# Reordering the start of the mixer: first weight load, memory-norm statistics, rotation angles and the first two SSM drives

A Trainium2 kernel in raw Bass, reviewed for correctness before it was run.

## The reference

~~~python
import math
import jax, jax.numpy as jnp
from jax import lax
import numpy as np
D_MODEL = 1024
BATCH = 1
SEQ = 256
DEPTH = 1
ATT_WIDTH = D_MODEL // 2
ATT_HEAD_DIM = 64
ATT_HEADS = ATT_WIDTH // ATT_HEAD_DIM
MOBA_BLOCK = 256
MOBA_TOPK = 3
MOBA_QCHUNK = 64
SSM_WIDTH = D_MODEL // 2
SSM_GROUP = 16
SSM_GROUPS = SSM_WIDTH // SSM_GROUP
SSM_STATE = 64
IN_WIDTH = 3 * ATT_WIDTH + SSM_WIDTH + 2 * D_MODEL
MEM_LEN = 256
XATTN_HEADS = 4
XATTN_HEAD_DIM = D_MODEL // 8
XATTN_WIDTH = XATTN_HEADS * XATTN_HEAD_DIM
N_EXPERTS = 32
EXPERT_TOPK = 4
D_FF = D_MODEL
SWIGLU_LIMIT = 7.0
SWIGLU_ALPHA = 1.702
MOE_BLOCK = 256
RMS_EPS = 1e-6
NEG_INF = -1e30
kernel_name = "hybrid_moba_s5_xattn_moe_layer"
def rmsnorm(x, g):
    xf = x.astype(jnp.float32)
    y = xf * lax.rsqrt(jnp.mean(xf * xf, axis=-1, keepdims=True) + RMS_EPS)
    return (y * g.astype(jnp.float32)).astype(x.dtype)
def moba_attention(q, k, v):
    B, H, S, Dh = q.shape
    nb = -(-S // MOBA_BLOCK)
    sp = nb * MOBA_BLOCK
    pad = ((0, 0), (0, 0), (0, sp - S), (0, 0))
    q, k, v = jnp.pad(q, pad), jnp.pad(k, pad), jnp.pad(v, pad)
    kb = k.reshape(B, H, nb, MOBA_BLOCK, Dh)
    vb = v.reshape(B, H, nb, MOBA_BLOCK, Dh)
    kmean = jnp.mean(kb.astype(jnp.float32), axis=3)
    topk = min(MOBA_TOPK, nb)
    nc = sp // MOBA_QCHUNK
    qc = q.reshape(B, H, nc, MOBA_QCHUNK, Dh).transpose(2, 0, 1, 3, 4)
    scale = Dh ** -0.5
    gather_blocks = jax.vmap(jax.vmap(lambda blocks, idx: blocks[idx]))
    def chunk(args):
        qi, ci = args
        qf = qi.astype(jnp.float32)
        start = ci * MOBA_QCHUNK
        own = start // MOBA_BLOCK
        qpos = start + jnp.arange(MOBA_QCHUNK)
        gate = jnp.einsum('bhqd,bhnd->bhqn', qf, kmean)
        gate = jnp.where(jnp.arange(nb) < own, gate, NEG_INF)
        _, sel = lax.top_k(gate, topk)
        valid = sel < own
        ks = gather_blocks(kb, sel)
        vs = gather_blocks(vb, sel)
        s_sel = jnp.einsum('bhqd,bhqkjd->bhqkj', qf, ks.astype(jnp.float32)) * scale
        s_sel = jnp.where(valid[..., None], s_sel, NEG_INF).reshape(B, H, MOBA_QCHUNK, topk * MOBA_BLOCK)
        k_own = lax.dynamic_index_in_dim(kb, own, axis=2, keepdims=False)
        v_own = lax.dynamic_index_in_dim(vb, own, axis=2, keepdims=False)
        s_own = jnp.einsum('bhqd,bhjd->bhqj', qf, k_own.astype(jnp.float32)) * scale
        kpos = own * MOBA_BLOCK + jnp.arange(MOBA_BLOCK)
        s_own = jnp.where(kpos[None, :] <= qpos[:, None], s_own, NEG_INF)
        p = jax.nn.softmax(jnp.concatenate([s_sel, s_own], axis=-1), axis=-1)
        p_sel = p[..., :topk * MOBA_BLOCK].reshape(B, H, MOBA_QCHUNK, topk, MOBA_BLOCK)
        p_own = p[..., topk * MOBA_BLOCK:]
        out = (jnp.einsum('bhqkj,bhqkjd->bhqd', p_sel, vs.astype(jnp.float32))
               + jnp.einsum('bhqj,bhjd->bhqd', p_own, v_own.astype(jnp.float32)))
        return out.astype(q.dtype)
    outs = lax.map(chunk, (qc, jnp.arange(nc)))
    return outs.transpose(1, 2, 0, 3, 4).reshape(B, H, sp, Dh)[:, :, :S]
def s5_ssm(u, a_re, a_im, log_dt, b_re, b_im, c_re, c_im, d_skip):
    B, S, G, C = u.shape
    uf = u.astype(jnp.float32)
    lam = lax.complex(jnp.minimum(a_re.astype(jnp.float32), -1e-4), a_im.astype(jnp.float32))
    dt = jnp.exp(log_dt.astype(jnp.float32))[:, None]
    lam_bar = jnp.exp(lam * dt)
    b_c = lax.complex(b_re.astype(jnp.float32), b_im.astype(jnp.float32))
    c_c = lax.complex(c_re.astype(jnp.float32), c_im.astype(jnp.float32))
    b_bar = ((lam_bar - 1.0) / lam)[..., None] * b_c
    bu = jnp.einsum('gpc,bsgc->sbgp', b_bar, uf.astype(jnp.complex64))
    a = jnp.broadcast_to(lam_bar[None, None], (S, 1, G, SSM_STATE))
    def combine(left, right):
        a1, b1 = left
        a2, b2 = right
        return a1 * a2, a2 * b1 + b2
    _, xs = lax.associative_scan(combine, (a, bu), axis=0)
    y = jnp.einsum('gcp,sbgp->bsgc', c_c, xs).real + d_skip.astype(jnp.float32) * uf
    return y.astype(u.dtype)
def hybrid_mixer(h, g, w_in, a_re, a_im, log_dt, b_re, b_im, c_re, c_im, d_skip,
                 w_glu, w_proj_a, w_out):
    B, S, _ = h.shape
    n = rmsnorm(h, g)
    z = n @ w_in
    splits = [ATT_WIDTH, 2 * ATT_WIDTH, 3 * ATT_WIDTH, 3 * ATT_WIDTH + SSM_WIDTH,
              3 * ATT_WIDTH + SSM_WIDTH + D_MODEL]
    q, k, v, u, ga, gb = jnp.split(z, splits, axis=-1)
    to_heads = lambda t: t.reshape(B, S, ATT_HEADS, ATT_HEAD_DIM).transpose(0, 2, 1, 3)
    ya = moba_attention(to_heads(q), to_heads(k), to_heads(v))
    ya = ya.transpose(0, 2, 1, 3).reshape(B, S, ATT_WIDTH) @ w_proj_a
    yb = s5_ssm(u.reshape(B, S, SSM_GROUPS, SSM_GROUP), a_re, a_im, log_dt,
                b_re, b_im, c_re, c_im, d_skip).reshape(B, S, SSM_WIDTH)
    zb = jax.nn.gelu(yb) @ w_glu
    yb = zb[..., :D_MODEL] * jax.nn.sigmoid(zb[..., D_MODEL:])
    merged = jax.nn.sigmoid(ga) * ya + jax.nn.sigmoid(gb) * yb
    return merged @ w_out
def cross_attention(h, mem, g, g_mem, w_xq, w_xkv, w_xo):
    B, S, _ = h.shape
    M = mem.shape[1]
    n = rmsnorm(h, g)
    mn = rmsnorm(mem, g_mem)
    q = (n @ w_xq).reshape(B, S, XATTN_HEADS, XATTN_HEAD_DIM)
    kv = mn @ w_xkv
    k = kv[..., :XATTN_WIDTH].reshape(B, M, XATTN_HEADS, XATTN_HEAD_DIM)
    v = kv[..., XATTN_WIDTH:].reshape(B, M, XATTN_HEADS, XATTN_HEAD_DIM)
    s = jnp.einsum('bshd,bmhd->bhsm', q, k).astype(jnp.float32) * (XATTN_HEAD_DIM ** -0.5)
    p = jax.nn.softmax(s, axis=-1).astype(v.dtype)
    o = jnp.einsum('bhsm,bmhd->bshd', p, v).reshape(B, S, XATTN_WIDTH)
    return o @ w_xo
def moe_ffn(x2, w_router, b_router, w_gu, b_gu, w_dn, b_dn):
    T, D = x2.shape
    logits = (x2 @ w_router + b_router).astype(jnp.float32)
    top_v, top_i = lax.top_k(logits, EXPERT_TOPK)
    gates = jax.nn.softmax(top_v, axis=-1)
    N = T * EXPERT_TOPK
    e_flat = top_i.reshape(N)
    order = jnp.argsort(e_flat)
    e_sorted = e_flat[order]
    tok_sorted = order // EXPERT_TOPK
    gate_sorted = gates.reshape(N)[order]
    counts = jnp.bincount(e_flat, length=N_EXPERTS)
    starts = jnp.cumsum(counts) - counts
    padded = ((counts + MOE_BLOCK - 1) // MOE_BLOCK) * MOE_BLOCK
    pends = jnp.cumsum(padded)
    pstarts = pends - padded
    dest = pstarts[e_sorted] + jnp.arange(N) - starts[e_sorted]
    nblk = -(-N // MOE_BLOCK) + N_EXPERTS
    buf = jnp.zeros((nblk * MOE_BLOCK, D), x2.dtype).at[dest].set(x2[tok_sorted])
    blk_expert = jnp.clip(jnp.searchsorted(pends, jnp.arange(nblk) * MOE_BLOCK, side='right'),
                          0, N_EXPERTS - 1)
    def expert_block(args):
        xb, e = args
        gu = xb @ w_gu[e] + b_gu[e]
        gate = jnp.minimum(gu[:, :D_FF], SWIGLU_LIMIT)
        up = jnp.clip(gu[:, D_FF:], -SWIGLU_LIMIT, SWIGLU_LIMIT)
        hid = (up + 1.0) * gate * jax.nn.sigmoid(SWIGLU_ALPHA * gate)
        return hid @ w_dn[e] + b_dn[e]
    out = lax.map(expert_block, (buf.reshape(nblk, MOE_BLOCK, D), blk_expert)).reshape(nblk * MOE_BLOCK, D)
    y = out[dest] * gate_sorted.astype(out.dtype)[:, None]
    return jax.ops.segment_sum(y, tok_sorted, num_segments=T)
def setup_inputs(seed: int = 0) -> dict:
    key = jax.random.key(seed)
    ks = jax.random.split(key, 32)
    L = DEPTH
    f32 = jnp.float32
    nrm = lambda k, shape, scale: jax.random.normal(k, shape, f32) * scale
    gain = lambda k, shape: 1.0 + 0.02 * jax.random.normal(k, shape, f32)
    return {
        "x": nrm(ks[0], (BATCH, SEQ, D_MODEL), 1.0),
        "mem": nrm(ks[1], (BATCH, MEM_LEN, D_MODEL), 1.0),
        "g_mix": gain(ks[2], (L, D_MODEL)),
        "w_in": nrm(ks[3], (L, D_MODEL, IN_WIDTH), D_MODEL ** -0.5),
        "a_re": -0.5 + nrm(ks[4], (L, SSM_GROUPS, SSM_STATE), 0.01),
        "a_im": math.pi * jnp.arange(SSM_STATE, dtype=f32)[None, None, :]
                + nrm(ks[5], (L, SSM_GROUPS, SSM_STATE), 0.01),
        "log_dt": jax.random.uniform(ks[6], (L, SSM_GROUPS), f32, math.log(1e-3), math.log(1e-1)),
        "b_re": nrm(ks[7], (L, SSM_GROUPS, SSM_STATE, SSM_GROUP), (2 * SSM_GROUP) ** -0.5),
        "b_im": nrm(ks[8], (L, SSM_GROUPS, SSM_STATE, SSM_GROUP), (2 * SSM_GROUP) ** -0.5),
        "c_re": nrm(ks[9], (L, SSM_GROUPS, SSM_GROUP, SSM_STATE), (2 * SSM_STATE) ** -0.5),
        "c_im": nrm(ks[10], (L, SSM_GROUPS, SSM_GROUP, SSM_STATE), (2 * SSM_STATE) ** -0.5),
        "d_skip": nrm(ks[11], (L, SSM_GROUPS, SSM_GROUP), 1.0),
        "w_glu": nrm(ks[12], (L, SSM_WIDTH, 2 * D_MODEL), SSM_WIDTH ** -0.5),
        "w_proj_a": nrm(ks[13], (L, ATT_WIDTH, D_MODEL), ATT_WIDTH ** -0.5),
        "w_out": nrm(ks[14], (L, D_MODEL, D_MODEL), D_MODEL ** -0.5),
        "g_xattn": gain(ks[15], (L, D_MODEL)),
        "g_mem": gain(ks[16], (L, D_MODEL)),
        "w_xq": nrm(ks[17], (L, D_MODEL, XATTN_WIDTH), D_MODEL ** -0.5),
        "w_xkv": nrm(ks[18], (L, D_MODEL, 2 * XATTN_WIDTH), D_MODEL ** -0.5),
        "w_xo": nrm(ks[19], (L, XATTN_WIDTH, D_MODEL), XATTN_WIDTH ** -0.5),
        "g_moe": gain(ks[20], (L, D_MODEL)),
        "w_router": nrm(ks[21], (L, D_MODEL, N_EXPERTS), D_MODEL ** -0.5),
        "b_router": nrm(ks[22], (L, N_EXPERTS), 0.01),
        "w_gu": nrm(ks[23], (L, N_EXPERTS, D_MODEL, 2 * D_FF), D_MODEL ** -0.5),
        "b_gu": nrm(ks[24], (L, N_EXPERTS, 2 * D_FF), 0.01),
        "w_dn": nrm(ks[25], (L, N_EXPERTS, D_FF, D_MODEL), D_FF ** -0.5),
        "b_dn": nrm(ks[26], (L, N_EXPERTS, D_MODEL), 0.01),
        "g_final": gain(ks[27], (D_MODEL,)),
    }
def reference(x, mem, g_mix, w_in, a_re, a_im, log_dt, b_re, b_im, c_re, c_im, d_skip,
              w_glu, w_proj_a, w_out, g_xattn, g_mem, w_xq, w_xkv, w_xo,
              g_moe, w_router, b_router, w_gu, b_gu, w_dn, b_dn, g_final):
    h = x
    for l in range(DEPTH):
        h = h + hybrid_mixer(h, g_mix[l], w_in[l], a_re[l], a_im[l], log_dt[l], b_re[l], b_im[l],
                             c_re[l], c_im[l], d_skip[l], w_glu[l], w_proj_a[l], w_out[l])
        h = h + cross_attention(h, mem, g_xattn[l], g_mem[l], w_xq[l], w_xkv[l], w_xo[l])
        n = rmsnorm(h, g_moe[l]).reshape(-1, D_MODEL)
        h = h + moe_ffn(n, w_router[l], b_router[l], w_gu[l], b_gu[l], w_dn[l], b_dn[l]).reshape(h.shape)
    return rmsnorm(h, g_final)
_drawn_inputs = setup_inputs
def setup_inputs(seed=0):
    import zlib
    import numpy as np
    out = dict(_drawn_inputs(seed))
    spreads = {}
    factors = {'g_mix': 2.851,
     'a_re': 64.0,
     'c_im': 4.448,
     'g_xattn': 8.0,
     'g_mem': 4.612,
     'b_gu': 44.001,
     'b_dn': 50.538,
     'g_final': 9.724,
     'g_moe': 5.639,
     'b_router': 8.0}
    for name, (base, spread) in spreads.items():
        noise = np.random.default_rng([zlib.crc32(name.encode()), seed]).standard_normal(out[name].shape)
        drawn = base * np.exp(spread * noise) if base else spread * noise
        out[name] = __import__('jax').numpy.asarray(drawn.astype(out[name].dtype))
    for name, factor in factors.items():
        out[name] = (out[name] * factor).astype(out[name].dtype)
    return out
~~~

## The kernel before

This version passed the check below.

Parts that the change does not touch are left out, as marked.

~~~python
from contextlib import ExitStack
import concourse.bass as bass
from concourse import mybir
F32 = mybir.dt.float32
BF16 = mybir.dt.bfloat16
I32 = mybir.dt.int32
U32 = mybir.dt.uint32
ALU = mybir.AluOpType
ACT = mybir.ActivationFunctionType
AX = mybir.AxisListType.X
P = 128
D = 1024
S = 256
TT = S // P
KD = D // P
HEADS, DH = 8, 64
XH, XDH = 4, 128
G, NS, GC = 32, 64, 16
PAIRS = G // 2
QG = 4
E, TOPK, FF = 32, 4, 1024
SLOTS = 64
ROUNDS = S // SLOTS
AHEAD = 16
HALF = 512
EPS = 1e-6
NEG = -1e30
LIMIT, ALPHA = 7.0, 1.702
ROUND = 12582912.0
TWO_PI = 6.2831850
OFF = 16384.0
FW = 6
SLOT = 2048
STEPS = PAIRS + 2
MM = 4
R_ARE, R_LDT, R_DSK, R_AIM, R_GAIN = 0, 32, 48, 64, 80
N_ROWS = R_GAIN + 4 * KD
# ... lines 38 to 55 left out
def units():
    def tiles(name, t):
        return [((name, t, kq), "dve") for kq in range(2)]
    out = tiles("nT", 0) + [(("rows",), "dve")] + tiles("nT", 1)
    out += [(("u", c), "act") for c in range(4)] + [(("q", c), "act") for c in range(4)]
    out += [(("Bd", 0), "dve"), (("Bd", 1), "dve"), (("C", 0), "dve"), (("C", 1), "dve")]
    out += [(("k", c), "act") for c in range(4)] + [(("v", hf, t), "act") for hf in range(2) for t in range(TT)]
    for j in range(STEPS):
# ... lines 64 to 88 left out
def build_layer(nc, x, mem, g_mix, w_in, a_re, a_im, log_dt, b_re, b_im, c_re, c_im, d_skip, w_glu, w_proj_a,
# ... lines 90 to 99 left out
    with ExitStack() as ctx:
        sem_names = {}
        def sem(name):
            sem_names[name] = ctx.enter_context(nc.semaphore(name))
# ... lines 104 to 107 left out
        arena = ctx.enter_context(nc.sbuf_tensor("arena", [P, total], F32))
# ... lines 109 to 135 left out
        a0 += 3072
        Bd = at(a0, 1024).rearrange("p (w q m) -> p w q m", w=2, q=QG)
        a0 += 1024
        assert a0 <= ring0 + 24576
# ... lines 140 to 151 left out
        xn_base = take(TT * D)
        xn = at(xn_base, TT * D).rearrange("p (t n) -> p t n", t=TT)
        xpT = at(xn_base, 2048).rearrange("p (b m s) -> p b m s", b=4, m=TT)
        nT_base = take(KD * S)
        nT = at(nT_base, KD * S).rearrange("p (k s) -> p k s", k=KD)
        attnT = at(take(4 * S), 4 * S).rearrange("p (c s) -> p c s", c=4)
        kx_base = take(4 * S)
# ... lines 159 to 162 left out
        mergedT = at(merged_base, KD * S).rearrange("p (k s) -> p k s", k=KD)
        junk = at(merged_base, TT * D).rearrange("p (t n) -> p t n", t=TT)
        n2T = at(merged_base, KD * S).rearrange("p (k s) -> p k s", k=KD)
        xp = at(merged_base, 2048).rearrange("p (b t s) -> p b t s", b=4, t=TT)
# ... lines 167 to 196 left out
        topi = ctx.enter_context(nc.sbuf_tensor("topi", [P, TT, 8], U32))
        topf = at(take(16), 16).rearrange("p (t e) -> p t e", t=TT)
        brt = at(take(E), E)
        rounds_i = ctx.enter_context(nc.sbuf_tensor("rounds_i", [P, 1], I32))
# ... lines 201 to 213 left out
        GT = moe(S)
# ... lines 215 to 220 left out
        psum = ctx.enter_context(nc.psum_tensor("psum", [P, 8, HALF], F32))
        BU, Y, DN = 4, 6, 7
        own_bank = {("logits", 0): BU, ("logits", 1): BU + 1, ("pos",): DN, ("GT",): BU}
        x_in = [sem(f"x_in{t}") for t in range(TT)]
        mem_in, rows_in, b_in, c_in = sem("mem_in"), sem("rows_in"), sem("b_in"), sem("c_in")
        w_in_s = [sem(f"weights_in{s}") for s in range(FW)]
        router_in, gfin_in = sem("router_in"), sem("gfin_in")
# ... lines 228 to 230 left out
        rows_used = sem("rows_used")
        mm = sem("mm")
        unit_read = {"dve": sem("dve_read"), "act": sem("act_read")}
        sq = sem("sq")
# ... lines 235 to 264 left out
        def ready(eng, u):
            eng.wait_ge(mm, number[u] + 1)
        def evacuated(eng, u):
            eng.wait_ge(unit_read[reader[u]], rank[u] + 1)
        def later_rounds(eng, body):
# ... lines 270 to 277 left out
                sp.wait_ge(gu_used, (i - 2) * KD + k + 1)
                sp.dma_start(gu_slots[b][k], w_gu[0].rearrange("e (k p) n -> (e k) p n", p=P)
                             [bass.ds(e * KD + k, 1)].rearrange("a p n -> p (a n)")).then_inc(gu_in[b][k], 16)
        def dn_loads(sp, i, e):
            for k in range(FF // P):
                sp.wait_ge(dn_used, (i - 1) * (FF // P) + k + 1)
                sp.dma_start(dn_ring[k], w_dn[0].rearrange("e (k p) n -> (e k) p n", p=P)
                             [bass.ds(e * (FF // P) + k, 1)].rearrange("a p n -> p (a n)")).then_inc(dn_in[k], 16)
        def rest_of_loads(sp, first):
            with sp.Fori(0, E // 2 - 1) as e2:
                for b in range(2):
                    e = e2 * 2 + b
                    gu_loads(sp, first + e + 2, e + 2, b)
                    dn_loads(sp, first + e + 1, e + 1)
            dn_loads(sp, first + E - 1, E - 1)
        @block.sync
        def _(sp):
            for t in range(TT):
                sp.dma_start(h[:, t, :], x[0, t * P:(t + 1) * P, :]).then_inc(x_in[t], 16)
            def load(n):
                name, cut, c = order[n]
                if n >= FW:
                    if last_user[n - FW] is None:
                        sp.wait_ge(rows_used, last_user[:n - FW + 1].count(None))
                    else:
                        ready(sp, last_user[n - FW])
                w, dst = weights[name], front[n % FW]
                if cut == "rows":
                    sp.dma_start(dst.rearrange("p (k n) -> p k n", k=2),
                                 w.rearrange("(k p) n -> p k n", p=P)[:, c:c + 2, :]).then_inc(w_in_s[n % FW], 16)
                else:
                    k = 8 if cut == "cols" else 4
                    sp.dma_start(dst.rearrange("p (k n) -> p k n", k=k),
                                 w.rearrange("(k p) n -> p k n", p=P)[:, :, c:c + SLOT // k]).then_inc(w_in_s[n % FW], 16)
            load(0)
            sp.wait_ge(cleared, 1)
            for r, src in ((R_ARE, a_re[0].rearrange("(j two) p -> j two p", two=2)),
                           (R_AIM, a_im[0].rearrange("(j two) p -> j two p", two=2))):
                sp.dma_start(rows[r:r + PAIRS, :].rearrange("j (two p) -> j two p", two=2), src).then_inc(rows_in, 16)
            sp.dma_start(ldt[R_LDT:R_LDT + PAIRS, :], log_dt[0].rearrange("(j two) -> j two", two=2)).then_inc(rows_in, 16)
            for i, g in enumerate((g_mix, g_xattn, g_mem, g_moe)):
                sp.dma_start(rows[R_GAIN + i * KD:R_GAIN + (i + 1) * KD, :], g[0].rearrange("(k p) -> k p", p=P)).then_inc(rows_in, 16)
            sp.dma_start(rows[R_DSK:R_DSK + QG, :].rearrange("q (g c) -> q g c", c=GC),
                          d_skip[0].rearrange("(q g) c -> q g c", q=QG)).then_inc(rows_in, 16)
            load(1)
            sp.wait_ge(cleared, 3)
            for w, b in enumerate((b_re, b_im)):
                for two in range(2):
                    sp.dma_start(b_raw[two * NS:(two + 1) * NS, w, :, two * GC:(two + 1) * GC],
                                 b[0].rearrange("(j two) p c -> two p j c", two=2)[two]).then_inc(b_in, 16)
            for w, c in enumerate((c_re, c_im)):
                for dup in range(2):
                    sp.dma_start(c_raw[:, w, :, dup * NS:(dup + 1) * NS],
                                 c[0].rearrange("(q g) c p -> (g c) q p", q=QG)).then_inc(c_in, 16)
            for n in range(2, FW):
                load(n)
            ready(sp, ("nT", 1, 1))
            for t in range(TT):
                sp.dma_start(xn[:, t, :], mem[0, t * P:(t + 1) * P, :]).then_inc(mem_in, 16)
            for n in range(FW, len(order)):
                load(n)
            sp.wait_ge(merged_s, KD)
            for part in range(3):
                sp.dma_start(bgu_raw[part * E:(part + 1) * E, :], b_gu[0]).then_inc(bgu_in, 16)
            for k in range(KD):
                sp.dma_start(gu_even[k], w_gu[0, 0, k * P:(k + 1) * P, :]).then_inc(gu_in[0][k], 16)
            for k in range(FF // P):
                sp.dma_start(dn_ring[k], w_dn[0, 0, k * P:(k + 1) * P, :]).then_inc(dn_in[k], 16)
            sp.dma_start(router, w_router[0].rearrange("(k p) e -> p k e", p=P)).then_inc(router_in, 16)
            sp.dma_start(bdn[0:E, :], b_dn[0]).then_inc(router_in, 16)
            sp.dma_start(brt[0:1, :], b_router).then_inc(router_in, 16)
            for k, place in enumerate(gu_odd):
                if k == 0:
                    ready(sp, ("xq", 3))
                elif k == 2:
                    sp.wait_ge(bgu_s, 1)
                elif k == 3:
                    ready(sp, ("xo", TT - 1, 1))
                elif k == 6:
# ... lines 357 to 374 left out
        def _(pool):
# ... lines 376 to 402 left out
            for j in range(PAIRS):
# ... lines 404 to 407 left out
                else:
                    evacuated(pool, ("C", 1))
                for w in range(2):
                    last = gp.tensor_tensor(prod[:, j % 4, w], state[:, j % 2],
# ... lines 412 to 418 left out
            pool.wait_ge(gu_used, KD + 1)
            pool.dma_start(gfin, g_final.partition_broadcast(P)).then_inc(gfin_in, 16)
            root(5)
        @block.scalar
        def _(act):
            sa = nc.scalar
            def squares(t, src, scratch):
                sa.activation(scratch, src, ACT.Square, accum_out=stat[:, t:t + 1]).then_inc(sq, 1)
            act.wait_ge(cleared, 2)
            sa.activation(stat[:, 42:43], stat[:, 43:44], ACT.Square)
            for t in range(TT):
                act.wait_ge(x_in[t], 16)
                squares(t, h[:, t, :], junk[:, t, :])
            def evacuate(u, dst, scale=1.0, func=ACT.Copy, part=slice(0, P)):
                ready(act, u)
                sa.activation(dst, psum[part, bank_of(u), 0:dst.free_size()], func, scale=scale).then_inc(unit_read["act"], 1)
            act.wait_ge(par_s, 1)
            sa.activation(par[:, 3], cols[:, R_LDT:R_LDT + 16], ACT.Tanh, scale=1.0 / 16).then_inc(apar_s, 1)
            act.wait_ge(par_s, 2)
            sa.activation(par[:, 5], par[:, 4], ACT.Tanh, scale=0.5).then_inc(apar_s, 1)
            act.wait_ge(par_s, 3)
            for w in range(2):
                last = sa.activation(par[:, 8 + w], par[:, 6 + w], ACT.Sin, scale=TWO_PI)
            sa.activation(par[:, 10], par[:, 13], ACT.Sin, scale=TWO_PI / 2).then_inc(apar_s, 1)
            def turn(g):
                act.wait_ge(ang_s, g + 1)
                t = turns[:, 4 * g:4 * g + 4].rearrange("p j c s -> p (j c s)")
                sa.activation(t, t, ACT.Sin, scale=TWO_PI).then_inc(turn_s, 1)
            for c in range(4):
                evacuate(("u", c), uT[:, c, :])
            for c in range(4):
                evacuate(("q", c), qT[:, c, :])
            for c in range(4):
                evacuate(("k", c), kT[:, c, :])
            for hf in range(2):
                for t in range(TT):
                    evacuate(("v", hf, t), v_sb[:, t, hf * 256:(hf + 1) * 256])
                turn(hf)
            act.wait_ge(mem_in, 32)
            for t in range(TT):
                squares(t, xn[:, t, :], junk[:, t, :])
            turn(2)
            turn(3)
            def exps(hd):
                act.wait_ge(smax_s, hd + 1)
                b = sc[:, hd % 2]
                sa.activation(b[:, 0:P], b[:, 0:P], ACT.Exp, bias=stat[:, 12:13] if hd % 2 == 0 else stat[:, 14:15],
                              accum_out=stat[:, 16 + 2 * (hd % 2):17 + 2 * (hd % 2)])
                sa.activation(b[:, P:384], b[:, P:384], ACT.Exp, bias=stat[:, 13:14] if hd % 2 == 0 else stat[:, 15:16],
                              accum_out=stat[:, 17 + 2 * (hd % 2):18 + 2 * (hd % 2)]).then_inc(exp_s, 1)
            def gelu_square(q):
                act.wait_ge(gl1, q + 1)
                sa.activation(gtmp, yskip, ACT.Square).then_inc(gl2, 1)
            def gelu_tanh(q):
                act.wait_ge(gl3, q + 1)
                sa.activation(gtmp, gtmp, ACT.Tanh, scale=0.7978845608028654).then_inc(gl2, 1)
            for j in range(STEPS):
                if j % 2 == 0 and j < PAIRS:
                    exps(j // 2)
                if j % 2 == 0 and j >= 2:
                    hd = j // 2 - 1
                    if hd:
                        ready(act, ("O", hd - 1))
                    evacuate(("T", hd), scT)
                if j % 2 == 1 and j >= 3:
                    hd = (j - 3) // 2
                    part = slice(DH * (hd % 2), DH * (hd % 2) + DH)
                    evacuate(("O", hd), attnT[part, hd // 2, :], part=part)
                if j < PAIRS:
                    evacuate(("z", j), gates[:, j, :], scale=0.5, func=ACT.Tanh)
                if j % 4 == 1 and 5 <= j < PAIRS:
                    gelu_square((j - 5) // 4)
                if j % 4 == 2 and 5 <= j < PAIRS:
                    gelu_tanh((j - 6) // 4)
            gelu_square(3)
            gelu_tanh(3)
# ... lines 495 to 498 left out
            for t in range(TT):
                evacuated(act, ("out", t, 1))
                squares(t, h[:, t, :], xn[:, t, :])
            for c in range(4):
                evacuate(("xk", c), kxT[:, c, :])
# ... lines 504 to 523 left out
            for t in range(TT):
                evacuated(act, ("xo", t, 1))
                squares(t, h[:, t, :], xn[:, t, :])
            for t in range(TT):
                act.wait_ge(rt1, t + 1)
# ... lines 529 to 570 left out
            for t in range(TT):
                act.wait_ge(acc_s, t + 1)
                squares(t, psum[:, 2 * t:2 * t + 2, :].rearrange("p b n -> p (b n)"), xn[:, t, :])
        @block.vector
        def _(dve):
# ... lines 576 to 581 left out
            def normalise(n, t, src):
                dve.wait_ge(rstd_s, 2 * n + t - 1)
                ve.tensor_scalar(xn[:, t, :], src[:, t, :], stat[:, 4 + t:5 + t], None, ALU.mult).then_inc(xn_s, 1)
            def transposed(name, g, t, dst):
                for kq in range(2):
# ... lines 587 to 601 left out
            fence()
            transposed("nT", 0, 0, nT)
            fence().then_inc(read, 1)
            are, dt, lre, frac = par[:, 0], par[:, 1], par[:, 4], par[:, 2]
            ve.tensor_scalar(are, cols[:, R_ARE:R_ARE + 16], -1e-4, None, ALU.min).then_inc(par_s, 1)
            transposed("nT", 0, 1, nT)
            dve.wait_ge(apar_s, 1)
            def one_over_ratio(dst, t, tmp):
# ... lines 610 to 689 left out
            fence()
            reduce(turn_b, turn_b, big)
            for c, add in ((0, 0.25), (1, 0.0)):
                reduce(turn_a[:, :, c, :], ta, big, add)
            fence()
            def angles(g):
                js = slice(4 * g, 4 * g + 4)
                four = turns[:, js].rearrange("p j c s -> p (j c s)")
                for c in range(2):
                    ve.tensor_tensor(turns[:, js, c, :].rearrange("p j (a b) -> p j a b", a=16),
                                     turn_a[:, js, c, :].unsqueeze(3).broadcast_to((P, 4, 16, 16)),
                                     turn_b[:, js, :].unsqueeze(2).broadcast_to((P, 4, 16, 16)), ALU.add)
                fence()
                ve.tensor_scalar(whole, four, ROUND, ROUND, ALU.add, ALU.subtract)
                fence()
                ve.tensor_tensor(four, four, whole, ALU.subtract).then_inc(ang_s, 1)
            angles(0)
            for w in range(2):
                u = ("Bd", w)
                ready(dve, u)
                ve.tensor_copy(Bd[:, w], psum[:, bank_of(u), :].rearrange("p (q m) -> p q m", q=QG)).then_inc(read, 1)
            for w in range(2):
                u = ("C", w)
                ready(dve, u)
                for two in range(2):
                    sl = slice(two * NS, (two + 1) * NS)
                    src = psum[sl, bank_of(u), :].rearrange("p (j m) -> p j m", j=PAIRS)[:, :, two * GC:(two + 1) * GC]
                    dst = Ct[sl, :, :, two * GC:(two + 1) * GC]
                    if w == 0:
                        ve.tensor_copy(dst[:, 0], src)
                        last = ve.tensor_scalar(dst[:, 1], src, -1.0, None, ALU.mult)
                    else:
                        last = ve.tensor_scalar(dst[:, 2], src, -1.0, None, ALU.mult)
                last.then_inc(read, 1)
            for g in range(1, 4):
                angles(g)
            for t in range(TT):
                mean_square(2, t)
            for t in range(TT):
                normalise(2, t, xn)
            def scan(j):
                bank = BU + j % 2
                dve.wait_ge(bu_s, j + 1)
                dve.wait_ge(turn_s, j // 4 + 1)
                bu = psum[:, bank, :].rearrange("p (c s) -> p c s", c=2)
                ve.tensor_tensor(m_cos, bu, turns[:, j, 0, :].unsqueeze(1).broadcast_to((P, 2, S)), ALU.mult)
                ve.tensor_tensor(m_sin, bu, turns[:, j, 1, :].unsqueeze(1).broadcast_to((P, 2, S)), ALU.mult).then_inc(bu_read, 1)
                fence()
                ve.tensor_tensor(drive[:, 0], m_cos[:, 0], m_sin[:, 1], ALU.add)
                ve.tensor_tensor(drive[:, 1], m_cos[:, 1], m_sin[:, 0], ALU.subtract)
                fence()
                if j >= 2:
                    dve.wait_ge(prod_s, j - 1)
                for c in range(2):
                    last = ve.tensor_tensor_scan(state[:, j % 2, c], decay[:, j:j + 1].broadcast_to((P, S)), drive[:, c],
                                                 0.0, ALU.mult, ALU.add)
                last.then_inc(state_s, 1)
            def softmax_head(hd):
                u = ("S", hd)
                ready(dve, u)
                b = sc[:, hd % 2]
                if hd >= 2:
                    dve.wait_ge(mm, number[("T", hd - 2)] + 1)
                ve.scalar_tensor_tensor(b, psum[:, bank_of(u), 0:384], DH ** -0.5, mask, ALU.mult, ALU.add).then_inc(read, 1)
                fence()
                o = 12 + 2 * (hd % 2)
                ve.reduce_max(stat[:, 8:9], b[:, 0:P], AX)
                ve.reduce_max(stat[:, 9:10], b[:, P:384], AX)
                fence()
                ve.tensor_scalar(stat[:, o:o + 2], stat[:, 8:10], -1.0, None, ALU.mult).then_inc(smax_s, 1)
            def normalise_head(hd):
                dve.wait_ge(exp_s, hd + 1)
                b = sc[:, hd % 2]
                o = 16 + 2 * (hd % 2)
                ve.reciprocal(stat[:, 10:12], stat[:, o:o + 2])
# ... lines 765 to 781 left out
            for j in range(STEPS):
# ... lines 783 to 795 left out
                if j == PAIRS:
                    for t in range(TT):
                        transposed("memT", 2, t, nT)
            for c in range(KD):
                if c == 4:
# ... lines 801 to 804 left out
                ready(dve, u)
                evacuated(dve, ("z", PAIRS - 1))
                ve.scalar_tensor_tensor(gates[:, c, :], gates[:, c, :], 1.0, psum[:, bank_of(u), 0:S],
                                        ALU.add, ALU.mult).then_inc(read, 1)
            for c in range(KD):
                u = ("zb", c)
                evacuated(dve, ("zg", c))
                fence()
                ve.scalar_tensor_tensor(yskip, sc[:, c % 2, 0:S], 1.0, psum[:, bank_of(u), 0:S],
# ... lines 814 to 839 left out
            for hd in range(XH):
                evacuated(dve, ("XS", hd))
                ve.reciprocal(xstat[:, 24 + 2 * hd:26 + 2 * hd], xstat[:, 16 + 2 * hd:18 + 2 * hd])
                fence()
# ... lines 844 to 856 left out
            last.then_inc(bgu_s, 1)
            residual_norm("xo", 4, ("n3T", 3, 0, nT))
            transposed("n3T", 3, 1, nT)
            for part in range(3):
                rs = slice(part * E, (part + 1) * E)
# ... lines 862 to 963 left out
        def _(pe):
            te = nc.tensor
            done_blocks = [0]
            def open_unit(u):
                if number[u] >= MM:
                    evacuated(pe, plan[number[u] - MM][0])
                return psum[:, bank_of(u), :]
            def transposes(name, n_norm, t):
                for kq in range(2):
                    ps = open_unit((name, t, kq))
                    pe.wait_ge(xn_s, 2 * n_norm + t - 1)
                    for k in range(4):
                        last = te.transpose(ps[:, k * P:(k + 1) * P], xn[:, t, (4 * kq + k) * P:(4 * kq + k + 1) * P], ident)
                    last.then_inc(mm, 1)
            def next_block():
                n = done_blocks[0]
                done_blocks[0] += 1
                arrived(pe, n)
                return front[n % FW]
            def column_unit(u, w, c, rhs, kn):
                ps = open_unit(u)
                for k in range(kn):
                    last = te.matmul(ps[:, 0:S], w[:, k, c * P:(c + 1) * P], rhs[:, k, :], start=(k == 0), stop=(k == kn - 1))
                last.then_inc(mm, 1)
            pe.wait_ge(consts, 1)
            transposes("nT", 1, 0)
            ps = open_unit(("rows",))
            pe.wait_ge(ldt_rows, 1)
            te.transpose(ps[:, 0:N_ROWS], rows[0:N_ROWS, :], ident[0:N_ROWS, 0:N_ROWS]).then_inc(mm, 1)
            transposes("nT", 1, 1)
            def parameters():
                for w in range(2):
                    ps = open_unit(("Bd", w))
                    pe.wait_ge(bbar_s, 1)
                    for q in range(QG):
                        last = te.transpose(ps[:, q * P:(q + 1) * P], b_bar[:, w, 4 * q:4 * q + 4, :].rearrange("p j c -> p (j c)"), ident)
                    last.then_inc(mm, 1)
                for w in range(2):
                    ps = open_unit(("C", w))
                    pe.wait_ge(c_in, 64)
                    for q in range(QG):
                        last = te.transpose(ps[:, q * P:(q + 1) * P], c_raw[:, w, q, :], ident)
                    last.then_inc(mm, 1)
            evacuated(pe, ("nT", 1, 1))
            for name in ("u", "q", "k"):
                for hf in range(2):
                    w = next_block().rearrange("p (k n) -> p k n", k=KD)
                    for c in range(2):
                        column_unit((name, 2 * hf + c), w, c, nT, KD)
                if name == "q":
                    parameters()
            for hf in range(2):
                w = next_block().rearrange("p (k n) -> p k n", k=KD)
                for t in range(TT):
                    u = ("v", hf, t)
                    ps = open_unit(u)
                    for k in range(KD):
                        last = te.matmul(ps[:, 0:256], nT[:, k, t * P:(t + 1) * P], w[:, k, :], start=(k == 0), stop=(k == KD - 1))
                    last.then_inc(mm, 1)
            evacuated(pe, ("Bd", 1))
            def drive_in(j):
                if j >= 2:
                    pe.wait_ge(bu_read, j - 1)
                if j % 4 == 0:
                    evacuated(pe, ("u", j // 4))
                o = 32 * (j % 4)
                for w in range(2):
                    last = te.matmul(psum[:, BU + j % 2, w * S:(w + 1) * S], Bd[o:o + 32, w, j // 4, :],
                                     uT[o:o + 32, j // 4, :], start=True, stop=True)
                last.then_inc(bu_s, 1)
            def y_out(q):
                pe.wait_ge(prod_s, 4 * (q + 1))
                if q == 0:
                    evacuated(pe, ("C", 1))
                else:
                    pe.wait_ge(gl1, q)
                for n, (w, m, c) in enumerate(((0, 0, 0), (2, 0, 1), (1, 1, 1), (2, 1, 0))):
                    for jj in range(4):
                        last = te.matmul(psum[32 * jj:32 * jj + 32, Y, 0:S], Ct[:, w, 4 * q + jj, :], prod[:, jj, m, c, :],
                                         start=(n == 0), stop=(n == 3))
                last.then_inc(y_s, 1)
            def scores(hd):
                ps = open_unit(("S", hd))
                o, c = DH * (hd % 2), hd // 2
                if hd % 2 == 0:
                    evacuated(pe, ("k", c))
                te.matmul(ps[:, 0:P], qT[o:o + DH, c, 0:P], kT[o:o + DH, c, 0:P], start=True, stop=True)
                te.matmul(ps[:, P:384], qT[o:o + DH, c, P:S], kT[o:o + DH, c, :], start=True, stop=True).then_inc(mm, 1)
            def probs_T(hd):
                ps = open_unit(("T", hd))
                pe.wait_ge(prob_s, hd + 1)
                b = sc[:, hd % 2]
                for n in range(3):
                    last = te.transpose(ps[:, n * P:(n + 1) * P], b[:, n * P:(n + 1) * P], ident)
                last.then_inc(mm, 1)
            def weighted(hd):
                open_unit(("O", hd))
                evacuated(pe, ("T", hd))
                evacuated(pe, ("v", 1, 1))
                o = DH * (hd % 2)
                ps = psum[o:o + DH, bank_of(("O", hd)), :]
                te.matmul(ps[:, 0:S], v_sb[:, 0, hd * DH:(hd + 1) * DH], scT[:, 0:S], start=True, stop=False)
                te.matmul(ps[:, P:S], v_sb[:, 1, hd * DH:(hd + 1) * DH], scT[:, S:384], start=False, stop=True).then_inc(mm, 1)
            for j in range(STEPS):
                if j < PAIRS:
                    drive_in(j)
                if j % 2 == 0 and j < PAIRS:
                    scores(j // 2)
                if j % 2 == 0 and j >= 2:
                    probs_T(j // 2 - 1)
                if j % 2 == 1 and j >= 3:
                    weighted((j - 3) // 2)
                if j < PAIRS:
                    if j % 2 == 0:
                        w = next_block().rearrange("p (k n) -> p k n", k=KD)
                    column_unit(("z", j), w, j % 2, nT, KD)
                if j == PAIRS:
                    for t in range(TT):
                        transposes("memT", 2, t)
                if j % 4 == 0 and 4 <= j < PAIRS:
                    y_out((j - 4) // 4)
            evacuated(pe, ("O", HEADS - 1))
            for hf in range(2):
                w = next_block().rearrange("p (k n) -> p k n", k=4)
                for c in range(4):
                    column_unit(("ya", 4 * hf + c), w, c, attnT, 4)
                if hf == 0:
                    y_out(3)
            pe.wait_ge(gelu_s, 4)
            for hf in range(2):
                wa = next_block().rearrange("p (k n) -> p k n", k=4)
                wb = next_block().rearrange("p (k n) -> p k n", k=4)
                for c in range(4):
                    column_unit(("zb", 4 * hf + c), wa, c, geluT, 4)
                    column_unit(("zg", 4 * hf + c), wb, c, geluT, 4)
            def rows_out(name, src, blocks, source_ready):
                ws = [next_block().rearrange("p (k n) -> p k n", k=2) for _ in range(blocks)]
                for t in range(TT):
                    for hf in range(2):
                        open_unit((name, t, hf))
                    for k in range(2 * blocks):
                        source_ready(k)
                        for hf in range(2):
# ... lines 1107 to 1109 left out
                            if k == 2 * blocks - 1:
                                last.then_inc(mm, 1)
                        if t == TT - 1 and k % 2 == 1 and k < 2 * blocks - 1:
                            last.then_inc(rows_used, 1)
            rows_out("out", mergedT, 4, lambda k: pe.wait_ge(merged_s, k + 1))
            transposes("n2T", 3, 0)
            for hf in range(2):
                w = next_block().rearrange("p (k n) -> p k n", k=KD)
                for c in range(2):
                    if hf == c == 0:
                        evacuated(pe, ("memT", 1, 1))
                    column_unit(("xk", 2 * hf + c), w, c, nT, KD)
            transposes("n2T", 3, 1)
            evacuated(pe, ("n2T", 1, 1))
            for hf in range(2):
                w = next_block().rearrange("p (k n) -> p k n", k=KD)
                for c in range(2):
                    column_unit(("xq", 2 * hf + c), w, c, n2T, KD)
            for hd in range(XH):
                ps = open_unit(("XS", hd))
                evacuated(pe, ("xq", hd))
                for t in range(TT):
                    last = te.matmul(ps[:, t * S:(t + 1) * S], attnT[:, hd, t * P:(t + 1) * P], kxT[:, hd, :], start=True, stop=True)
                last.then_inc(mm, 1)
            for hf in range(2):
                w = next_block().rearrange("p (k n) -> p k n", k=KD)
                for t in range(TT):
                    ps = open_unit(("xv", hf, t))
                    for k in range(KD):
                        last = te.matmul(ps[:, 0:256], nT[:, k, t * P:(t + 1) * P], w[:, k, :], start=(k == 0), stop=(k == KD - 1))
                    last.then_inc(mm, 1)
            def xprobs_T(hd):
                ps = open_unit(("XT", hd))
                pe.wait_ge(xprob_s, hd + 1)
                for m in range(TT):
                    for t in range(TT):
                        last = te.transpose(ps[:, m * S + t * P:m * S + (t + 1) * P], xp[:, hd, t, m * P:(m + 1) * P], ident)
                last.then_inc(mm, 1)
            xprobs_T(0)
            for hd in range(XH):
                if hd + 1 < XH:
                    xprobs_T(hd + 1)
                ps = open_unit(("XO", hd))
                evacuated(pe, ("XT", hd))
                for m in range(TT):
                    last = te.matmul(ps[:, 0:S], vx[:, m, hd * XDH:(hd + 1) * XDH], xpT[:, hd, m, :], start=(m == 0), stop=(m == 1))
                last.then_inc(mm, 1)
            rows_out("xo", attnT, 2, lambda k: evacuated(pe, ("XO", k)))
            for t in range(TT):
                transposes("n3T", 4, t)
                ps = open_unit(("logits", t))
                pe.wait_ge(router_in, 48)
                evacuated(pe, ("n3T", t, 1))
                for k in range(KD):
                    te.matmul(ps[:, 0:E], nT[:, k, t * P:(t + 1) * P], router[:, k, :], start=(k == 0), stop=False)
                te.matmul(ps[:, 0:E], ones[0:1, 0:P], brt[0:1, :], start=False, stop=True).then_inc(mm, 1)
            def open_sum(t):
                for hf in range(2):
                    last = te.matmul(psum[:, 2 * t + hf, :], ident, h[:, t, hf * HALF:(hf + 1) * HALF], start=True, stop=False)
                last.then_inc(opened, 1)
            open_sum(0)
            ps = open_unit(("pos",))
            pe.wait_ge(chosen_s, TT)
            te.matmul(ps[:, 0:E], tri, chosen[:, 0, :], start=True, stop=True)
            te.matmul(ps[:, E:2 * E], ones, chosen[:, 0, :], start=True, stop=False)
            te.matmul(ps[:, E:2 * E], tri, chosen[:, 1, :], start=False, stop=True)
            te.matmul(ps[:, 2 * E:3 * E], ones, chosen[:, 0, :], start=True, stop=False)
            te.matmul(ps[:, 2 * E:3 * E], ones, chosen[:, 1, :], start=False, stop=True).then_inc(mm, 1)
            ps = open_unit(("GT",))
            pe.wait_ge(rt1, TT + 1)
            for t in range(TT):
                last = te.transpose(ps[0:E, t * P:(t + 1) * P], gate_w[:, t, 0:E], ident)
            last.then_inc(mm, 1)
            open_sum(1)
            def gather(i, b):
                pe.wait_ge(pick_s, i + 1)
                for k in range(KD):
                    for t in range(TT):
                        last = te.matmul(psum[:, 6, k * SLOTS:(k + 1) * SLOTS], xn[:, t, k * P:(k + 1) * P], pick[b][:, t, :],
                                         start=(t == 0), stop=(t == TT - 1))
                last.then_inc(gather_s, 1)
# ... lines 1191 to 1293 left out
_INS = ["x", "mem", "g_mix", "w_in", "a_re", "a_im", "log_dt", "b_re", "b_im", "c_re", "c_im", "d_skip", "w_glu",
        "w_proj_a", "w_out", "g_xattn", "g_mem", "w_xq", "w_xkv", "w_xo", "g_moe", "w_router", "b_router", "w_gu",
        "b_gu", "w_dn", "b_dn", "g_final"]
def kernel(**inputs):
# ... lines 1298 to 1303 left out
    for name in _INS:
        a = _np.ascontiguousarray(inputs[name])
        arrays[f"in_{name}"] = a
        args.append(nc.dram_tensor(f"in_{name}", a.shape, _mybir.dt.from_np(a.dtype), kind="ExternalInput").ap())
    out = nc.dram_tensor("out_dram", (1, S, D), F32, kind="ExternalOutput").ap()
# ... lines 1309 to 1312 left out
~~~

## The change

The change shortens the path into the fused SSM and attention loop by reordering work on four engines. The sync queue issues the small parameter rows before the first weight block. ScalarE squares the memory rows before the v evacuations, and VectorE normalises memory before the last angle group. TensorE issues the matmuls of the first two SSM drives ahead of the v projection, so that the first scan finds its input in PSUM.

~~~diff
--- before.py
+++ after.py
@@ -308,9 +308,8 @@
                 else:
                     k = 8 if cut == "cols" else 4
                     sp.dma_start(dst.rearrange("p (k n) -> p k n", k=k),
                                  w.rearrange("(k p) n -> p k n", p=P)[:, :, c:c + SLOT // k]).then_inc(w_in_s[n % FW], 16)
-            load(0)
             sp.wait_ge(cleared, 1)
             for r, src in ((R_ARE, a_re[0].rearrange("(j two) p -> j two p", two=2)),
                            (R_AIM, a_im[0].rearrange("(j two) p -> j two p", two=2))):
                 sp.dma_start(rows[r:r + PAIRS, :].rearrange("j (two p) -> j two p", two=2), src).then_inc(rows_in, 16)
@@ -318,8 +317,9 @@
             for i, g in enumerate((g_mix, g_xattn, g_mem, g_moe)):
                 sp.dma_start(rows[R_GAIN + i * KD:R_GAIN + (i + 1) * KD, :], g[0].rearrange("(k p) -> k p", p=P)).then_inc(rows_in, 16)
             sp.dma_start(rows[R_DSK:R_DSK + QG, :].rearrange("q (g c) -> q g c", c=GC),
                           d_skip[0].rearrange("(q g) c -> q g c", q=QG)).then_inc(rows_in, 16)
+            load(0)
             load(1)
             sp.wait_ge(cleared, 3)
             for w, b in enumerate((b_re, b_im)):
                 for two in range(2):
@@ -449,16 +449,16 @@
             for c in range(4):
                 evacuate(("q", c), qT[:, c, :])
             for c in range(4):
                 evacuate(("k", c), kT[:, c, :])
+            act.wait_ge(mem_in, 32)
+            for t in range(TT):
+                squares(t, xn[:, t, :], junk[:, t, :])
+            turn(0)
             for hf in range(2):
                 for t in range(TT):
                     evacuate(("v", hf, t), v_sb[:, t, hf * 256:(hf + 1) * 256])
-                turn(hf)
-            act.wait_ge(mem_in, 32)
-            for t in range(TT):
-                squares(t, xn[:, t, :], junk[:, t, :])
-            turn(2)
+                turn(1 + hf)
             turn(3)
             def exps(hd):
                 act.wait_ge(smax_s, hd + 1)
                 b = sc[:, hd % 2]
@@ -720,14 +720,15 @@
                         last = ve.tensor_scalar(dst[:, 1], src, -1.0, None, ALU.mult)
                     else:
                         last = ve.tensor_scalar(dst[:, 2], src, -1.0, None, ALU.mult)
                 last.then_inc(read, 1)
-            for g in range(1, 4):
-                angles(g)
+            angles(1)
+            angles(2)
             for t in range(TT):
                 mean_square(2, t)
             for t in range(TT):
                 normalise(2, t, xn)
+            angles(3)
             def scan(j):
                 bank = BU + j % 2
                 dve.wait_ge(bu_s, j + 1)
                 dve.wait_ge(turn_s, j // 4 + 1)
@@ -1011,17 +1012,8 @@
                     for c in range(2):
                         column_unit((name, 2 * hf + c), w, c, nT, KD)
                 if name == "q":
                     parameters()
-            for hf in range(2):
-                w = next_block().rearrange("p (k n) -> p k n", k=KD)
-                for t in range(TT):
-                    u = ("v", hf, t)
-                    ps = open_unit(u)
-                    for k in range(KD):
-                        last = te.matmul(ps[:, 0:256], nT[:, k, t * P:(t + 1) * P], w[:, k, :], start=(k == 0), stop=(k == KD - 1))
-                    last.then_inc(mm, 1)
-            evacuated(pe, ("Bd", 1))
             def drive_in(j):
                 if j >= 2:
                     pe.wait_ge(bu_read, j - 1)
                 if j % 4 == 0:
@@ -1030,8 +1022,19 @@
                 for w in range(2):
                     last = te.matmul(psum[:, BU + j % 2, w * S:(w + 1) * S], Bd[o:o + 32, w, j // 4, :],
                                      uT[o:o + 32, j // 4, :], start=True, stop=True)
                 last.then_inc(bu_s, 1)
+            evacuated(pe, ("Bd", 1))
+            drive_in(0)
+            drive_in(1)
+            for hf in range(2):
+                w = next_block().rearrange("p (k n) -> p k n", k=KD)
+                for t in range(TT):
+                    u = ("v", hf, t)
+                    ps = open_unit(u)
+                    for k in range(KD):
+                        last = te.matmul(ps[:, 0:256], nT[:, k, t * P:(t + 1) * P], w[:, k, :], start=(k == 0), stop=(k == KD - 1))
+                    last.then_inc(mm, 1)
             def y_out(q):
                 pe.wait_ge(prod_s, 4 * (q + 1))
                 if q == 0:
                     evacuated(pe, ("C", 1))
@@ -1064,9 +1067,9 @@
                 ps = psum[o:o + DH, bank_of(("O", hd)), :]
                 te.matmul(ps[:, 0:S], v_sb[:, 0, hd * DH:(hd + 1) * DH], scT[:, 0:S], start=True, stop=False)
                 te.matmul(ps[:, P:S], v_sb[:, 1, hd * DH:(hd + 1) * DH], scT[:, S:384], start=False, stop=True).then_inc(mm, 1)
             for j in range(STEPS):
-                if j < PAIRS:
+                if 2 <= j < PAIRS:
                     drive_in(j)
                 if j % 2 == 0 and j < PAIRS:
                     scores(j // 2)
                 if j % 2 == 0 and j >= 2:
~~~

## The check

The check is the build for the chip, then a run in the instruction-level simulator with its race detector on. The run must end, and the outputs must be finite and agree with the reference within bounds. The ways it can end:

A. it passes
B. a data race: two accesses to the same memory (SBUF, PSUM or DRAM) that nothing orders, a PSUM bank conflict among them
C. a semaphore race: a wait that different increments can meet, or an increment or clear that is not ordered with a wait and can change what the wait sees
D. deadlock or hang: instructions wait on each other for ever, whether the build finds the cycle, the simulator stops, or the run times out
E. NaN or inf turns up in an output or on the way
F. wrong values: finite, but they differ from the reference by more than the check allows
G. a read of memory that was never written or still holds another tile's data, or an access out of bounds
H. the build refuses the kernel: no space, an operand or instruction that the hardware rules do not allow, or a check of the builder such as low-precision accumulation
I. the chip stops the program with an error

## The review, before the run

**Deadlock, the main risk of moved waits.** ScalarE now runs u, q, k, `act.wait_ge(mem_in, 32)`, two squares, `turn(0)`, v(0,·), `turn(1)`, v(1,·), `turn(2)`, `turn(3)`.
- The memory DMAs wait only on `ready(sp, ("nT", 1, 1))` and stand before `load(6)`, so they need no v evacuation.
- Their two increments of 16 make exactly 32, so the wait means both have landed.
- VectorE does `angles(0)`, Bd, C, `angles(1)`, `angles(2)`, then `mean_square(2, t)`. That needs the memory squares, which need k3 evacuated.
- With `MM = 4`, k3 opens after C1 is evacuated, and C1 precedes `angles(1)`. The chain runs backward in VectorE's program, so there is no cycle.
- `turn(3)` needs `ang_s` 4, given after `normalise(2, ·)`. That needs `rstd_s` 3 and 4, which follow from squares that ScalarE has already issued. The old order also needed those roots before the first scan, so Pool must compute them ahead of its `prod` loop. The early Pool lines are hidden, which leaves a small doubt.

**Counts.** `ang_s` and `turn_s` still rise from 1 to 4 in group order. `sq` still goes x, x, mem, mem. `bu_s` rises once per j: 0 and 1 before v, then 2 to 15 under `if 2 <= j < PAIRS`, sixteen in all with no repeat. `drive_in` adds no unit and takes no weight block, so `number`, `rank` and `done_blocks` keep their values.

**PSUM.** `drive_in(0)` and `drive_in(1)` write banks 4 and 5. Units without an own bank rotate through banks 0 to 3, and the units that own banks 4 and 5 come much later. `drive_in(2)` rewrites bank 4 only after `pe.wait_ge(bu_read, 1)`. Both early drives read `uT[:, 0]`, covered by `evacuated(pe, ("u", 0))`, and Bd, covered by `evacuated(pe, ("Bd", 1))`. No accumulation group is open: k is stopped and v has not started.

**junk.** The memory squares now write it without first waiting for `ang_s` 2. They still follow C1's evacuation through k3, so the Bd and C transposes, all earlier VectorE work and `angles(0)` are ordered before them. Of VectorE's work, only `angles(1)` is newly unordered. It uses the same `whole` as `angles(2)` and `angles(3)`, which were already unordered against these squares in the passing version. An overlap with `whole` would have raced before. The `turns` slice of group 1 must survive until its scans, so it cannot share these bytes either.

**xn and stat.** The memory load still waits for the last nT transpose. `normalise(2, t, xn)` waits on `rstd_s`, which follows the square's read. `stat[:, 0:2]` is rewritten only after u to k are evacuated, which follow the first normalisation.

**turns.** Each group is a separate slice. VectorE writes group 3 while ScalarE may take the sine of an earlier group in place. `scan(j)` waits for `turn_s` of its own group.

**First weight load.** `load(0)` keeps its slot and its semaphore. The new wait in front, `cleared` 1, does not depend on TensorE. The row DMAs are the same set, so the `rows_in` total is unchanged.

**v.** v(0,0) to v(1,1) open on k0 to k3, all evacuated before ScalarE reaches the memory wait. S0 onwards opens on v as before.

**Shapes and numerics.** No operand, dtype or arithmetic order inside a result changes.

**Least trusted place.** The end of `angles(3)` now meets the loop without the normalisation between them. If hidden scratch such as `whole` overlaps `m_cos`, the last read of `whole` and the scan's first write have no fence between them. That would be a same-engine write after read. The visible code shows no such overlap.

Chances: A 0.88, B 0.05, C 0.01, D 0.03, E 0.003, F 0.01, G 0.01, H 0.004, I 0.003.

Forecast: A.

## The result

The version passed the check.

## An earlier try

An earlier version of this change failed with a data race:

~~~text
RaceCondition: Single-core race (core 0)
READ(arena) without proper synchronization with prior op WRITE(arena) which is Activation instruction #30, but this READ is only synchronized with Activation instructions through #22.
Prior Instruction I-1103 : ACT Activation wait:S[ang_s]>=4 out=[dt.float32@arena_set+6144:[[53184, 128], [1, 2048]]] in=[dt.float32@arena_set+6144:[[53184, 128], [1, 2048]], 0, 6.283185, 0] func=ActivationFunctionType.Sin  update:S[turn_s]++1
Current Instruction I-1105 : ACT Activation wait:S[ang_s]>=4 out=[dt.float32@arena_set+6144:[[53184, 128], [1, 2048]]] in=[dt.float32@arena_set+6144:[[53184, 128], [1, 2048]], 0, 6.283185, 0] func=ActivationFunctionType.Sin  update:S[turn_s]++1
~~~

From that version to this one:

~~~diff
--- before.py
+++ after.py
@@ -453,19 +453,18 @@
             act.wait_ge(mem_in, 32)
             for t in range(TT):
                 squares(t, xn[:, t, :], junk[:, t, :])
             turn(0)
             for hf in range(2):
                 for t in range(TT):
                     evacuate(("v", hf, t), v_sb[:, t, hf * 256:(hf + 1) * 256])
                 turn(1 + hf)
             turn(3)
-            turn(3)
             def exps(hd):
                 act.wait_ge(smax_s, hd + 1)
                 b = sc[:, hd % 2]
                 sa.activation(b[:, 0:P], b[:, 0:P], ACT.Exp, bias=stat[:, 12:13] if hd % 2 == 0 else stat[:, 14:15],
                               accum_out=stat[:, 16 + 2 * (hd % 2):17 + 2 * (hd % 2)])
                 sa.activation(b[:, P:384], b[:, P:384], ACT.Exp, bias=stat[:, 13:14] if hd % 2 == 0 else stat[:, 15:16],
                               accum_out=stat[:, 17 + 2 * (hd % 2):18 + 2 * (hd % 2)]).then_inc(exp_s, 1)
             def gelu_square(q):
                 act.wait_ge(gl1, q + 1)
~~~

## Which parts matter

Each of these was run through the same check:

- the change without its part at lines 322 to 453 (from `load(1)`) of the kernel before: deadlocked ("DeadlockException: Deadlock detected! / simulate(): machine quiescent with 29 timeline(s) still parked — deadlock: /   core 0 I-1061: parked on SemWait { wait: SyncWait { sync_type: semaphore, id: 118, ant_name: Some("mm"), wait_mode: sem_ge_imm, wait_value: Some(6), wait_reg: None }, receive_overhead_ns: 8 }")
- the change without its part at lines 1015 to 1023 (from `for hf in range(2):`) of the kernel before: failed with a data race ("PsumBankConflict: PSUM bank conflict (core 0): PE WRITE(psum) and the earlier Activation READ(psum) both use PSUM bank 1, partitions 0-31, and nothing orders them: the earlier instruction is Activation instruction #24 and engine PE is only synchronized with Activation instructions through #20. Two engines may not access one 2048-byte PSUM bank within the same 32-partition quadrant at the same time, reads included and whether or not their bytes overlap (here partitions 0-127 on Activation and 0-127 on PE): the bank is one single-ported RAM per partition a")
- the change without its part at lines 1034 to 1068 (from `def y_out(q):`) of the kernel before: deadlocked ("DeadlockException: Deadlock detected! / simulate(): machine quiescent with 18 timeline(s) still parked — deadlock: /   core 0 I-1091: parked on SemWait { wait: SyncWait { sync_type: semaphore, id: 118, ant_name: Some("mm"), wait_mode: sem_ge_imm, wait_value: Some(22), wait_reg: None }, receive_overhead_ns: 8 }")

## Why

The pass rests on three things: every moved wait still has its signal earlier on the way to it, every moved write keeps its own wait, and each moved piece appears exactly once.

**Memory statistics against the angles.** VectorE now places `normalise(2, t, xn)` before `angles(3)`. ScalarE places the memory squares before `turn(0)`, so they stand well before `turn(3)`. VectorE's wait for the memory roots therefore depends on squares issued before ScalarE first waits on `ang_s`. Had the squares been placed after `turn(3)`, ScalarE would wait for `ang_s` 4 while VectorE, short of `angles(3)`, waited for those squares. That variant was not run.

**The rotations.** `turn(0)`, `turn(1 + hf)` and `turn(3)` cover groups 0 to 3 once each. The earlier try had `turn(3)` twice and stopped with a data race. ScalarE's instructions count out as follows:
- 1 warm-up, 2–3 x squares, 4–8 parameters
- 9–12 u, 13–16 q, 17–20 k
- 21–22 memory squares, 23 `turn(0)`, 24–25 v(0,·), 26 `turn(1)`
- 27–28 v(1,·), 29 `turn(2)`, 30 the first `turn(3)`

The report's #30 is that first `turn(3)`, and #22 is the last memory square, the latest ScalarE work that VectorE waited for before `angles(3)`. Both calls met `ang_s` 4, and nothing ordered the second call's read after the first call's write. It would also have taken the sine of group 3 twice; the values were not compared.

**The first weight load.** `load(0)` was taken from one place and added at another. The run without the part from `load(1)` lacked the addition, so block 0 was never loaded. It lacked ScalarE's new squares and `turn(0)` too. The visible list gives five units before u0, so `mm` 6 is u0. ScalarE's `evacuate(("u", c), uT[:, c, :])` waits there, ahead of where the missing squares would stand. TensorE calls `next_block()` before u0's matmuls, and the missing block fits its stopping there, though the body of `arrived` is left out.

**The v projection and early drives.** v moved after `drive_in(0)` and `drive_in(1)`. The run that kept the old v loop as well projected v twice. v(1,1) is unit 24 and opens on unit 20, k3, so the first loop synchronised TensorE through ScalarE #20. The second v(0,0) reopened on an older evacuation and wrote bank 1 while #24, the evacuation of v(0,0), was unordered against it. This matches the report.

The run without the new v loop raised `mm` only to 21, k3. In ScalarE's order, `evacuate(("v", hf, t)` for v(0,0) waits for 22. In TensorE's order the `STEPS` loop comes next, and `scores(0)` opens a unit. If S0 is unit 25, which is left out above, it waits for that same evacuation.

**Drive counts and banks.** Two early drives plus `if 2 <= j < PAIRS` make 16 increments of `bu_s`. They write banks 4 and 5, while v's bank in the report is 1. `evacuated(pe, ("Bd", 1))` and the wait on u0 inside `drive_in` protect their operands. Keeping `if j < PAIRS:` would have repeated drives 0 and 1; that was not run alone.

**Not settled.** The arena places of `whole`, `turn_a` and `turn_b` and the bodies of `root`, `mean_square` and `arrived` are left out. The pass speaks for them only as a whole. No run shows whether the order is faster.

## On a chip

A simulator pass does not show that the new order is faster on a chip, nor that ScalarE's table values there stay within the same bounds; nothing shown settles either. The moved PSUM accesses are ordered by increments attached to the producing instructions, which the Trainium skill's page "PSUM — Partial Sum Buffer" asks for on hardware, unless the increment is put on a drain.

## The review in hindsight

The forecast was right. The deciding step was the deadlock trace: `turn(3)` needs `ang_s` 4, which follows the normalisation, and its roots "follow from squares that ScalarE has already issued". That is the coupling between the ScalarE and VectorE hunks on which the new order depends.

Its unit arithmetic also stands. "v(0,0) to v(1,1) open on k0 to k3" agrees with the bank-conflict report, in which TensorE was synchronised through ScalarE #20, the evacuation of k3. Counting sixteen `bu_s` increments "with no repeat" and four groups in order was the right check: the earlier try failed on a repeated `turn(3)`.

The junk argument is sound for `whole`. It traced k3 back to C1's evacuation and noted that later angle groups, with the same scratch, were already unordered against the squares in the passing version.

The place named as least trusted, a possible overlap of `whole` and `m_cos`, drew no report in the passing run. Its location is left out above, so the doubt was fair.

## What to carry to other kernels

When work is moved within or between engine programs, check that each piece is removed once and added once. In the runs above a missing load and a missing projection deadlocked, a repeated projection gave a PSUM bank conflict, and a repeated in-place activation gave a data race. A threshold wait such as `ang_s` at 4 does not guard a second call, since it is already met. For every moved producer, check that it still stands before any wait on its own engine that indirectly needs it.
